# A change to a kernel

A Trainium2 kernel in raw Bass. Each change is traced through the code before it is run; then its result is given, and at the end why.

## The inputs

From the reference program:

~~~python
D_MODEL = 1024
BATCH = 1
SEQ = 256
DEPTH = 1
CTX_LEN = 256
GRID_W = 64
POOL_WINDOWS = (2, 4, 8, 16)
POOL_GROUPS = len(POOL_WINDOWS)
POOL_GROUP_DIM = 128
POOL_WIDTH = POOL_GROUPS * POOL_GROUP_DIM
GLA_HEADS = 4
GLA_DK = D_MODEL // 2
GLA_DV = D_MODEL
GLA_HK = GLA_DK // GLA_HEADS
GLA_HV = GLA_DV // GLA_HEADS
GLA_GATE_RANK = 16
GLA_GATE_NORMALIZER = 16.0
GLA_CHUNK = 64
N_BRANCHES = 2
IN_WIDTHS = (POOL_WIDTH, GLA_DK, GLA_DK, GLA_DV, GLA_DV, N_BRANCHES * D_MODEL, 2 * GLA_GATE_RANK)
IN_SPLITS = tuple(int(s) for s in np.cumsum(IN_WIDTHS)[:-1])
D_IN = int(sum(IN_WIDTHS))
N_GROUPS = 4
EXPERTS_PER_GROUP = 8
N_EXPERTS = N_GROUPS * EXPERTS_PER_GROUP
TOP_K_IN_GROUP = 2
D_EXPERT = D_MODEL // 2
MOD_CHUNKS = 6
EPS = 1e-6
DEPTH_2 = 2
HEAD_DIM = 64
N_MIXERS = 2
MOBA_HEADS = 16
MOBA_BLOCK = 256
MOBA_TOPK = 3
MOBA_Q_CHUNK = 32
DIL_GROUPS = ((128, 1), (512, 4), (2048, 16))
DIL_HEADS_PER_GROUP = 4
DIL_HEADS = DIL_HEADS_PER_GROUP * len(DIL_GROUPS)
def setup_inputs(seed=0):
    out = dict(first_inputs(seed))
    for name, value in second_inputs(seed + 1).items():
        if name != "x":
            out[name + "_2"] = value
    return out
def setup_inputs(seed=0):
    import zlib
    import numpy as np
    out = dict(_drawn_inputs(seed))
    spreads = {}
    factors = {'c_ctx': 3.33,
     'norm1_g': 3.456,
     'gla_a2_f': 3.613,
     'gla_a2_b': 3.747,
     'gla_onorm_g': 6.762,
     'pool_scale': 3.187,
     'router_grp_b': 64.0,
     'router_exp_b': 64.0,
     'norm2_g': 8.0}
    for name, (base, spread) in spreads.items():
        noise = np.random.default_rng([zlib.crc32(name.encode()), seed]).standard_normal(out[name].shape)
        drawn = base * np.exp(spread * noise) if base else spread * noise
        out[name] = jnp.asarray(drawn.astype(out[name].dtype))
    for name, factor in factors.items():
        out[name] = (out[name] * factor).astype(out[name].dtype)
    return out
~~~

## The kernel

This version passes the check below. Parts that the changes do not touch are left out, as marked.

~~~python
import numpy as np
import concourse.bass as bass
from concourse import mybir
from contextlib import ExitStack
P = 128
D = 1024
KT = D // P
T = 256
TT = T // P
CH = 64
NCH = T // CH
NH = 4
HV = 256
DK = NH * P
RANK = 16
# ... lines 16 to 19 left out
FF = 4096
# ... lines 21 to 31 left out
def constants():
# ... lines 33 to 43 left out
    for g, w in enumerate(WINDOWS):
        lo = np.clip(t % CH - w // 2, 0, CH)
        hi = np.clip(t % CH + w // 2, 0, CH)
# ... lines 47 to 56 left out
    at, cols, n = {}, [], 0
    for name, a in parts.items():
        a = np.asarray(a, np.float32)
        at[name] = (n, a.shape[1])
# ... lines 61 to 72 left out
CONST_AT, _ = constants()
# ... lines 74 to 88 left out
TURN = [("x", 0, "A"), ("x", 1, "V")]
for _j in range(EXPERTS_PER_TURN):
    TURN += [("up", _j, "V")] + [("w", 0, "A"), ("w", 1, "V")] * (_j == 0) + [("down", _j, "V")]
TURN_AT = {(kind, j): n for n, (kind, j, _) in enumerate(TURN)}
MODS = (0, 2, 1, 3)
# ... lines 94 to 103 stand in the diff
    for l in range(2):
        for i in range(len(PRODUCTS[l])):
            key = product_half(l, i)[:2]
            order += [key] * (key not in order)
        order += [(f"proj{l}", s) for s in range(2)]
        order += [(f"{kind}{l}", s) for s in range(FF // 512) for kind in ("ff_in", "ff_out")]
    return {key: n for n, key in enumerate(order)}
def bank_plan():
    order = [("vectors", 0, "V")]
# ... lines 113 to 136 left out
    for tt in range(TT):
        order += [("hT", 2 * tt, "A"), ("hT", 2 * tt + 1, "A"), ("router", tt, "A")]
    order += [("logits", 0, "V")]
    order += [("rank", 0, "V"), ("count", 0, "V")]
    order += [("moe", (turn, kind, j), o) for turn in range(TURNS) for kind, j, o in TURN]
# ... lines 142 to 148 stand in the diff
SLAB_AT = slab_plan()
_ORDER = bank_plan()
SLABS = list(SLAB_AT)
# ... lines 152 to 170 left out
NFF = FF // 256
PRE = [("w_in", s, u) for s in (2, 3, 1, 4, 0) for u in range(2)]
HALVES = [("w_in", s, u) for s in range(5, 11) for u in range(2)]
# ... lines 174 to 182 left out
HALF_AT = {key: n for n, key in enumerate(HALVES)}
WB, FB = 2, 3
# ... lines 185 to 196 left out
BANK_AT = {(name, i): n for n, (name, i, _) in enumerate(_ORDER)}
OWNER = [o for _, _, o in _ORDER]
def build(nc, a, out):
# ... lines 200 to 206 left out
    with ctx:
# ... lines 208 to 217 left out
        K1 = 1024
# ... lines 219 to 223 left out
        def at(o, *dims):
            n = int(np.prod(dims))
            assert o + n <= ARENA
            names = " ".join(f"x{i}" for i in range(len(dims)))
            v = arena[:, o:o + n] if o + n <= LOW else above[:, o - LOW:o - LOW + n]
            if len(dims) == 1:
                return v
            return v.rearrange(f"p ({names}) -> p {names}", **{f"x{i}": d for i, d in enumerate(dims)})
# ... lines 232 to 238 left out
        x_mod = at(32 * K1, KT, T)
# ... lines 240 to 267 left out
        eq, key, one, two, next_ = (at(44 * K1 + 768 + TT * NE * i, TT, NG, EG) for i in range(5))
# ... lines 269 to 285 left out
        dcol = at(17 * K1, TT, P)
        dcomb = at(17 * K1 + 256, T)
        def split_at(name, o, *dims):
# ... lines 289 to 296 stand in the diff
        w3lo = split_at("w3lo", 34 * K1, SLAB // 2)
        hres = at(20 * K1, TT, D)
        rsum_ = at(22 * K1, TT, D)
# ... lines 300 to 306 left out
        by_sin = at(35 * K1 + 512, 2, T)
        att = at(34 * K1, 3, TT, GROUP * HD)
        vt = at(36 * K1, 2, TT, GROUP * HD)
# ... lines 310 to 316 stand in the diff
        hidlo = split_at("hidlo", 45 * K1 + 512, HB, 2, T)
        hhi = split_at("hhi", 20 * K1, KT, T)
        hlo = split_at("hlo", 18 * K1, KT, T)
        chi = split_at("chi", 42 * K1, KT, T)
        clo = split_at("clo", 22 * K1, KT, T)
# ... lines 322 to 339 left out
        mod = sb("mod", [P, 2 * KT, 2])
# ... lines 341 to 381 left out
        bank_full = sem("bank_full")
        freed = {"V": sem("bank_freed_by_vector"), "A": sem("bank_freed_by_scalar")}
# ... lines 384 to 394 left out
        d_hT = sem("dense_tokens_ready")
        d_full = sem("dense_bank_full")
        d_act = sem("dense_scalar_done")
# ... lines 398 to 404 stand in the diff
        def freed_by(g):
            return freed[OWNER[g]], sum(o == OWNER[g] for o in OWNER[:g + 1])
        def moved(eng, name, i):
            eng.wait_ge(*freed_by(BANK_AT[name, i]))
        m0 = BANK_AT["moe", (0, "x", 0)]
# ... lines 410 to 415 left out
        def turn_moved(eng, it, kind, j, back=0):
# ... lines 417 to 420 left out
            eng.wait_ge(freed[o], it * per + before)
        def finished(h):
            name, s, u = HALVES[h]
            if h in SUMMED:
                return summed, SUMMED.index(h) + 1
            if h < MIXER_HALVES:
                mixer_use = {"gla_br": ("ygla", 2 * s + u), "w_in": ("g", 2 * (s - 5) + u) if s < 7 else ("gate", 2 * (s - 7) + u)}
                return bank_full, BANK_AT[mixer_use[name]] + 1
# ... lines 429 to 436 stand in the diff
            k, w = src.shape[1], src.shape[2]
            raw = view(SLAB_AT[name, s], k, w)
            if h in SUMMED:
# ... lines 440 to 450 left out
            hi, lo = (t[:, 0:k * w].rearrange("p (k n) -> p k n", k=k) for t in pair)
# ... lines 452 to 489 left out
        def product_bank(i):
            return acc[:, 0, 512 * (i % 2):512 * (i % 2) + 512]
# ... lines 492 to 510 left out
        def w_in(s):
# ... lines 512 to 536 left out
        def _(sp):
# ... lines 538 to 563 left out
            for (name, s), n in SLAB_AT.items():
# ... lines 565 to 619 left out
                elif s == looped:
                    def loads_of_turn(it):
                        for j in range(looped, looped + per):
                            what, before = slab_freed(moe0 + j - ring_)
# ... lines 624 to 647 left out
        def _(act):
# ... lines 649 to 653 left out
            def take(name, i):
                act.wait_ge(bank_full, BANK_AT[name, i] + 1)
                return bank_of(name, i)
# ... lines 657 to 672 left out
            def split_hi(h):
                if h >= len(HALVES):
                    return
                name, s, _ = HALVES[h]
                n = SLAB_AT[name, s]
                act.wait_ge(landed[SLOT_OF[n]], 16 * NTH[n])
                if PRIOR[h] is not None:
                    act.wait_ge(*finished(PRIOR[h]))
                raw, hi, _ = half_of(h)
                if rotates(h):
                    act.activation(in_half(hi, 0), of_half(raw, 0), ACT.Copy)
                    act.activation(in_half(hi, 1), of_half(raw, 1), ACT.Copy).then_inc(G["whi_ready"], 1)
                else:
                    act.activation(hi, raw, ACT.Copy).then_inc(G["whi_ready"], 1)
            def pre_hi(i):
                raw, hi, _ = pre_half(i)
                n = SLAB_AT[PRE[i][:2]]
                act.wait_ge(landed[SLOT_OF[n]], 16 * NTH[n])
                if i >= 2:
                    act.wait_ge(*pre_finished(i - 2))
                act.activation(hi, raw, ACT.Copy).then_inc(G["prehi_ready"], 1)
# ... lines 694 to 697 left out
            for n, (src, name) in enumerate(((ctok, "ctx"), (xtok, "x"))):
# ... lines 699 to 702 left out
                act.wait_ge(G["square_ready"], TT * n + TT)
                pair = slice(TT * n, TT * n + TT)
                act.activation(nstd[:, pair], nss[:, pair], ACT.Sqrt, bias=oeps[:, 0:1], scale=1.0 / D).then_inc(G["nstd_ready"], 1)
            for i in range(4):
                tt, q = divmod(i, 2)
                b = take("c_tiles", i).rearrange("p (k t) -> p k t", k=4)
                act.activation(cT[:, 4 * q:4 * q + 4, tt * P:(tt + 1) * P], b, ACT.Copy).then_inc(freed["A"], 1)
            def c_affine(q):
                act.wait_ge(G["mod_ready"], q + 1)
                for kt in range(4 * q, 4 * q + 4):
                    act.activation(c_mod[:, kt, :], cT[:, kt, :], ACT.Identity, bias=mod[:, kt, 1:2], scale=scale1[:, 1, kt:kt + 1]).then_inc(G["c_ready"], 1)
            def x_hi(q):
                v = slice(4 * q, 4 * q + 4)
                act.wait_ge(G["h_ready"], 4 * q + 4)
                act.activation(hhi[:, v, :], x_mod[:, v, :], ACT.Copy).then_inc(G["hhi_ready"], 1)
            def c_hi(q):
                v = slice(4 * q, 4 * q + 4)
                act.wait_ge(G["c_ready"], 4 * q + 4)
                act.activation(chi[:, v, :], c_mod[:, v, :], ACT.Copy).then_inc(G["chi_ready"], 1)
            moved(act, "c_tiles", 3)
# ... lines 723 to 729 stand in the diff
            mod_rows(1)
            mod_rows(3)
            c_affine(1)
            x_hi(1)
            c_hi(1)
            b = take("lr", 0)
            act.wait_ge(G["lr_ones"], 1)
            for j in (2, 3):
                p_ = slice(32 * j, 32 * j + RANK)
                act.activation(lrT[p_, :], b[p_, 0:T], ACT.Copy).then_inc(G["lr_part"], 1)
            for tt in range(TT):
                for j in range(4):
                    act.activation(ez[j // 2][:, 2 * (j % 2) + tt, :], take("z", (tt, j)), ACT.Abs).then_inc(G["abs_ready"], 1)
                if tt == 0:
                    pre_hi(2)
# ... lines 745 to 750 stand in the diff
            def value_tokens(i):
# ... lines 752 to 758 stand in the diff
            for i in range(4):
                d, hp = divmod(i, 2)
                b = take("cum", i).rearrange("p (h t) -> p h t", h=2)
                act.activation(dec[:, 0, d, 2 * hp:2 * hp + 2, :], b, ACT.Exp)
                ins = act.activation(dec[:, 1, d, 2 * hp:2 * hp + 2, :], b, ACT.Exp, scale=-1.0)
                ins.then_inc(freed["A"], 1)
            for i in range(4):
                d, tt = divmod(i, 2)
                act.activation(remc[:, d, tt, :], take("remc", i), ACT.Exp).then_inc(freed["A"], 1)
            act.wait_ge(G["L_ready"], 4)
# ... lines 769 to 784 left out
            def state(h):
                if h >= 2:
                    act.wait_ge(bank_full, BANK_AT["o", h - 2] + 1)
                act.activation(S0[:, h % 2, :, :], take("s0", h).rearrange("p (d v) -> p d v", d=2), ACT.Copy).then_inc(freed["A"], 1)
            state(0)
            for h in range(NH):
# ... lines 791 to 794 left out
                ins.then_inc(freed["A"], 1)
# ... lines 796 to 800 left out
            act.activation(orstd[:, :, :], oss[:, :, :], ACT.Sqrt, bias=oeps[:, 0:1], scale=1.0 / HV).then_inc(G["ostd_ready"], 1)
            split_hi(0)
            act.activation(utok[:, 0, :], take("u", 0), ACT.Copy).then_inc(freed["A"], 1)
            split_hi(1)
# ... lines 805 to 813 stand in the diff
                ins = act.activation(gates[:, 2 * i:2 * i + 2, :], b.rearrange("p (k t) -> p k t", k=2), ACT.Sigmoid)
                ins.then_inc(freed["A"], 1)
                if i == 1:
                    moved(act, "oT", 3)
                    act.activation(ghi, gT, ACT.Copy).then_inc(G["ghi_ready"], 1)
            for i in range(4):
                split_hi(12 + i + WB)
                act.wait_ge(G["z_ready"], i + 1)
                v = slice(2 * i, 2 * i + 2)
                act.activation(zhi[:, v, :], sq[:, v, :], ACT.Copy).then_inc(G["zhi_ready"], 1)
            for h in range(16 + WB, MIXER_HALVES):
                split_hi(h)
            def token_std(n, tt, src, dst, eps, bias=0.0):
                act.activation(dst, src, ACT.Square, bias=bias, accum_out=lss[:, tt:tt + 1]).then_inc(G["ssq_ready"], 1)
                act.wait_ge(G["ssq_ready"], TT * n + tt + 1)
                act.activation(lstd[:, tt:tt + 1], lss[:, tt:tt + 1], ACT.Sqrt, bias=oeps[:, eps:eps + 1], scale=1.0 / D).then_inc(G["lstd_ready"], 1)
# ... lines 830 to 876 left out
            for g in range(4):
                p_ = slice(32 * g, 32 * g + 32)
# ... lines 879 to 921 left out
            for l in range(2):
                h0 = HALF_AT[f"qkv{l}", 0, 0]
# ... lines 924 to 980 left out
                else:
# ... lines 982 to 998 left out
                    act.wait_ge(G["share_diff"], 1)
                    act.activation(share[:, :, 0:DIL_H], share[:, :, 0:DIL_H], ACT.Exp).then_inc(G["share_exp"], 1)
# ... lines 1001 to 1011 left out
                split_hi(hf)
                for tt in range(TT):
                    layer_std(2 * l + 1, tt)
                    x_high(2 * l + 1, 2 * tt)
                    x_high(2 * l + 1, 2 * tt + 1)
# ... lines 1017 to 1026 stand in the diff
                if l == 0:
                    split_hi(HALF_AT["qkv1", 0, 0])
                for tt in range(TT):
                    layer_std(2 * l + 2, tt)
# ... lines 1031 to 1036 left out
        def _(dve):
# ... lines 1038 to 1042 left out
            def take(name, i):
                dve.wait_ge(bank_full, BANK_AT[name, i] + 1)
                return bank_of(name, i)
# ... lines 1046 to 1048 left out
            def split_lo(h):
                if h >= len(HALVES):
                    return
                raw, hi, lo = half_of(h)
                dve.wait_ge(G["whi_ready"], h + 1)
                if rotates(h):
                    dve.tensor_tensor(in_half(lo, 0), of_half(raw, 0), in_half(hi.bitcast(F32), 0), ALU.subtract)
                    dve.tensor_tensor(in_half(lo, 1), of_half(raw, 1), in_half(hi.bitcast(F32), 1), ALU.subtract).then_inc(G["split_ready"], 1)
                else:
                    dve.tensor_tensor(lo, raw, hi.bitcast(F32), ALU.subtract).then_inc(G["split_ready"], 1)
            def pre_lo(i):
                raw, hi, lo = pre_half(i)
                dve.wait_ge(G["prehi_ready"], i + 1)
                dve.tensor_tensor(lo, raw, hi.bitcast(F32), ALU.subtract).then_inc(G["prelo_ready"], 1)
# ... lines 1063 to 1072 left out
            dve.tensor_copy(cols[:, :], b[:, 0:NVEC]).then_inc(freed["V"], 1)
# ... lines 1074 to 1084 left out
                dve.tensor_tensor(dst, b, dst, ALU.add).then_inc(freed["V"], 1)
# ... lines 1086 to 1090 left out
                    dve.tensor_scalar(src[:, tt, :], src[:, tt, :], nstd[:, TT * n + tt:TT * n + tt + 1], None, ALU.mult).then_inc(G["tn_ready"], 1)
# ... lines 1092 to 1094 left out
                dve.tensor_copy(xT[:, 4 * q:4 * q + 4, tt * P:(tt + 1) * P], b).then_inc(freed["V"], 1)
            def x_lo(q):
                v = slice(4 * q, 4 * q + 4)
                dve.wait_ge(G["hhi_ready"], q + 1)
                dve.tensor_tensor(hlo[:, v, :], x_mod[:, v, :], hhi[:, v, :].bitcast(F32), ALU.subtract).then_inc(G["hlo_ready"], 1)
            def c_lo(q):
                v = slice(4 * q, 4 * q + 4)
                dve.wait_ge(G["chi_ready"], q + 1)
                dve.tensor_tensor(clo[:, v, :], c_mod[:, v, :], chi[:, v, :].bitcast(F32), ALU.subtract).then_inc(G["clo_ready"], 1)
            for q in range(2):
# ... lines 1105 to 1108 left out
                for r in range(2):
                    ins = dve.scalar_tensor_tensor(scale1[:, r, v], mod[:, KT + 4 * q:KT + 4 * q + 4, r], 1.0, col("norm1_g", 4 * q, 4), ALU.add, ALU.mult)
                ins.then_inc(G["mod_ready"], 1)
                moved(dve, "x_tiles", 3)
                dve.wait_ge(G["mod_ready"], q + 1)
                for kt in range(4 * q, 4 * q + 4):
# ... lines 1115 to 1122 stand in the diff
            b = take("lr", 0)
            for j in range(2):
                p_ = slice(32 * j, 32 * j + RANK)
                if j == 1:
                    dve.wait_ge(G["lr_part"], 2)
                ins = dve.tensor_copy(lrT[p_, :], b[p_, 0:T])
            ins.then_inc(freed["V"], 1)
            for tt in range(TT):
                for j in range(4):
                    dve.wait_ge(G["abs_ready"], 4 * tt + j + 1)
                    dve.tensor_scalar(L[:, 2 * j + tt, :], take("z", (tt, j)), 0.0, None, ALU.min).then_inc(freed["V"], 1)
                if tt == 0:
                    pre_lo(2)
# ... lines 1136 to 1148 stand in the diff
            for d in range(2):
                o = CH - 1 if d == 0 else 0
                dve.tensor_copy(decay[:, d, :, :], dec[:, 0, d, :, :].rearrange("p h (n t) -> p h n t", n=NCH)[:, :, :, o])
                link(dve.tensor_tensor(dec[:, 1, d, :, :], dec[:, 1, d, :, :], kT, ALU.mult))
            moved(dve, "remc", 3)
            for i in range(2):
                dve.wait_ge(G["kc_done"], i + 1)
# ... lines 1156 to 1161 left out
            for i in range(2):
# ... lines 1163 to 1166 left out
                ins.then_inc(freed["V"], 1)
# ... lines 1168 to 1186 left out
                dve.tensor_tensor(dst, src, f.unsqueeze(3).to_broadcast([P, NH, f.shape[2], CH]), ALU.mult).then_inc(G["keys_ready"], 1)
# ... lines 1188 to 1194 left out
                dve.tensor_copy(full_[:, :, end, :], queries[:, :, end, :]).then_inc(G["keys_ready"], 1)
# ... lines 1196 to 1203 left out
            for h in range(NH):
                if h >= 2:
                    dve.wait_ge(bank_full, BANK_AT["o", h - 2] + 1)
                for d in range(2):
# ... lines 1208 to 1212 left out
                    dve.tensor_copy(cross[:, h % 2, d, far], b[:, d, far]).then_inc(freed["V"], 1)
                dve.wait_ge(v_step, n_step[0])
                for k in range(2):
                    dve.tensor_tensor(cross[:, h % 2, k, P * k:P * k + P], diagonal[:, 0, k, :], diagonal[:, 1, k, :], ALU.add).then_inc(G["cross_ready"], 1)
                dve.wait_ge(G["cross_ready"], 2 * h + 2)
# ... lines 1218 to 1220 left out
            dve.wait_ge(G["ostd_ready"], 1)
            link(dve.reciprocal(orstd[:, :, :], orstd[:, :, :]))
            for tt in range(TT):
                v = otok[:, tt, :].rearrange("p (h v) -> p h v", h=NH)
                dve.tensor_tensor(v, v, orstd[:, tt, :].unsqueeze(2).to_broadcast([P, NH, HV]), ALU.mult).then_inc(G["on_ready"], 1)
            split_lo(0)
            split_lo(1)
# ... lines 1228 to 1248 stand in the diff
                if s == 7:
                    dve.wait_ge(G["ghi_ready"], 1)
                    dve.tensor_tensor(glo, gT, ghi.bitcast(F32), ALU.subtract).then_inc(G["glo_ready"], 1)
            dve.wait_ge(bc2_in, 16)
            moved(dve, "mod_bc", 9)
            link(dve.scalar_tensor_tensor(bc_gain2, bc_gain2, 1.0, bc_n2, ALU.add, ALU.mult))
            moved(dve, "gate", 7)
            for i in range(4):
                b = take("ypool", i).rearrange("p (k t) -> p k t", k=2)
                ins = dve.tensor_tensor(sq[:, 2 * i:2 * i + 2, :], b, gates[:, 2 * i:2 * i + 2, :], ALU.mult)
                ins.then_inc(freed["V"], 1)
            def z_low(i):
                dve.wait_ge(G["zhi_ready"], i + 1)
                v = slice(2 * i, 2 * i + 2)
# ... lines 1263 to 1278 stand in the diff
                dve.wait_ge(G["lstd_ready"], TT * n + tt + 1)
                link(dve.reciprocal(lrstd[:, tt:tt + 1], lstd[:, tt:tt + 1]))
            def summed_tile(n, tt):
                if tt == 0:
                    dve.wait_ge(acc_full, n + 1)
                else:
                    last = ("w_o", 1, 1) if n == 0 else HALVES[HALF_AT[f"ff_in{n // 2}", 0, 0] - 1] if n % 2 else (f"ff_out{n // 2 - 1}", FF // 512 - 1, 1)
                    dve.wait_ge(*finished(HALF_AT[last]))
# ... lines 1287 to 1289 left out
            def residual_of_mixer(tt, q):
                f = half[q]
                link(dve.tensor_tensor(tmp[:, tt, f], acc[:, tt, f], bc_g1[:, f], ALU.mult))
                dve.tensor_tensor(xres[:, tt, f], tmp[:, tt, f], xres[:, tt, f], ALU.add).then_inc(G["x1_ready"], 1)
            def gained(tt, q, n):
                dve.wait_ge(G["x1_ready"], n)
# ... lines 1296 to 1299 left out
                    dve.scalar_tensor_tensor(h2tok[:, tt, f], tmp[:, tt, f], lrstd[:, tt:tt + 1], bc_sh2[:, f], ALU.mult, ALU.add).then_inc(G["ht_ready"], 1)
# ... lines 1301 to 1325 left out
            dve.tensor_tensor(gdiff, lgg, of_tiles(gm), ALU.subtract).then_inc(G["lg_diff"], 1)
# ... lines 1327 to 1333 left out
            dve.scalar_tensor_tensor(next_, one, -3.0e38, lge, ALU.mult, ALU.add).then_inc(freed["V"], 1)
# ... lines 1335 to 1342 left out
            dve.tensor_tensor(chosen[:, :, :].rearrange(by_group, g=NG), eq, of_groups(grp), ALU.mult).then_inc(G["chosen_ready"], 1)
            dve.tensor_tensor(m2, m2, m1, ALU.subtract).then_inc(G["lg_diff"], 1)
# ... lines 1345 to 1348 left out
                dve.tensor_tensor(pick.rearrange("p a (j s) -> p a j s", s=SLOTS), slots, at_, ALU.is_equal).then_inc(G["pick_ready"], 1)
# ... lines 1350 to 1357 left out
            dve.tensor_tensor(pos[:, :, 0:NE], rank, chosen[:, :, :], ALU.mult).then_inc(freed["V"], 1)
# ... lines 1359 to 1368 left out
            dve.tensor_tensor(comb[:, :, 0:NE].rearrange(by_group, g=NG), one, of_groups(grp), ALU.mult).then_inc(G["comb_ready"], 1)
# ... lines 1370 to 1373 left out
            dve.tensor_scalar(flag[:, :], n_over[:, 0:1], float(CAP), None, ALU.is_gt).then_inc(G["flag_ready"], 1)
# ... lines 1375 to 1380 left out
                    dve.tensor_copy(dst, b).then_inc(freed["V"], 1)
# ... lines 1382 to 1403 left out
                    dve.tensor_copy(dcol, over[:, :, bass.ds(e, 1)].to_broadcast([P, TT, P])).then_inc(G["dcol_ready"], 1)
# ... lines 1405 to 1412 left out
                        dve.tensor_tensor(v, v, dcomb.unsqueeze(1).to_broadcast([P, 2, T]), ALU.mult).then_inc(G["dsilu_scaled"], 1)
# ... lines 1414 to 1425 left out
                dve.tensor_tensor(xlo[:, 4 * q:4 * q + 4, tt * P:(tt + 1) * P], b, v, ALU.subtract).then_inc(freed["V"], 1)
# ... lines 1427 to 1430 left out
                    dve.scalar_tensor_tensor(hres[:, tt, f], acc[:, tt, f], lrstd[:, tt:tt + 1], fin_g[:, f], ALU.mult, ALU.mult).then_inc(G["ht_ready"], 1)
# ... lines 1432 to 1468 left out
            for l in range(2):
                h0 = HALF_AT[f"qkv{l}", 0, 0]
# ... lines 1471 to 1482 left out
                    dve.scalar_tensor_tensor(by_sin, b, scale, st, ALU.mult, ALU.mult).then_inc(G["rope_read"], 1)
                    dve.wait_ge(*rotated_by(l, i))
                    dve.tensor_tensor(dst[:, 0, :], by_cos[:, 0, :], by_sin[:, 1, :], ALU.subtract)
                    dve.tensor_tensor(dst[:, 1, :], by_cos[:, 1, :], by_sin[:, 0, :], ALU.add).then_inc(G["rot_ready"], 1)
                def masked(g, j):
# ... lines 1488 to 1491 left out
                    dve.tensor_tensor(sc[:, j, :], ring[:, j, 0:SC_W], masks[:, g if l else 0, :], ALU.add).then_inc(G["masked"], 1)
# ... lines 1493 to 1496 left out
                    dve.tensor_reduce(nmax[:, 1, h:h + 1], sc[:, j, P:SC_W], AX.X, ALU.max, negate=True).then_inc(G["max_ready"], 1)
# ... lines 1498 to 1507 left out
                    dve.tensor_tensor(by_head(att[:, g % 3, :, :]), src, f, ALU.mult).then_inc(G["scaled_ready"], 1)
# ... lines 1509 to 1516 left out
                def low(g):
# ... lines 1518 to 1520 left out
                    dve.tensor_tensor(attlo[:, v, :], b, atthi[:, v, :].bitcast(F32), ALU.subtract).then_inc(G["attlo_ready"], 1)
# ... lines 1522 to 1541 left out
                else:
# ... lines 1543 to 1568 left out
                    dve.tensor_tensor(grouped(f12), over_groups(least[:, :, :]), grouped(n12), ALU.subtract).then_inc(G["share_diff"], 1)
                    dve.wait_ge(G["exp_ready"], heads_before(1, 3))
                    dve.wait_ge(G["share_exp"], 1)
# ... lines 1572 to 1575 left out
                    for g in range(2):
                        dve.wait_ge(G["att_ready"], g + 1)
# ... lines 1578 to 1580 left out
                    dve.wait_ge(G["weighted_done"], groups_before(1, 2) + 1)
# ... lines 1582 to 1584 left out
                    split_lo(h1_ + 2)
                hf = HALF_AT[f"ff_in{l}", 0, 0]
                split_lo(hf)
                layer_norm(2 * l + 1, ln_mix, (ln_in[0], 32 * (l + 1)))
                for i in range(1, FB):
# ... lines 1590 to 1606 stand in the diff
                if l == 0:
                    split_lo(HALF_AT["qkv1", 0, 0])
                layer_norm(2 * l + 2, ln_mlp, (ln_in[1], 32 * (l + 1)))
                if l == 0:
                    split_lo(HALF_AT["qkv1", 0, 0] + 1)
        @block.tensor
        def _(pe):
            def bank(name, i):
                g = BANK_AT[name, i]
                if g >= RB:
                    pe.wait_ge(*freed_by(g - RB))
                return bank_of(name, i)
# ... lines 1619 to 1622 left out
            def full(ins):
                ins.then_inc(bank_full, 1)
            def done(ins):
                ins.then_inc(used, 1)
# ... lines 1627 to 1649 left out
            def weights(h):
                pe.wait_ge(G["split_ready"], h + 1)
                return half_of(h)[1:]
            def f_half(b, h, hi, lo, ks=KT):
                wh, wl = weights(h)
                for kt in range(ks):
                    for j in range(2):
                        m = slice(j * P, (j + 1) * P)
# ... lines 1658 to 1664 stand in the diff
                    if w is wl:
                        pe.wait_ge(G["split_ready"], h + 1)
                    for kt in range(KT):
                        if kt % 4 == 0 and x is xlo:
                            moved(pe, "xT", (n, 2 + kt // 4))
# ... lines 1670 to 1679 stand in the diff
            full(pe.transpose(b[:, 0:NVEC], rows[0:NVEC, :], ident[0:NVEC, 0:NVEC]))
            for n, (name, src) in enumerate((("c_tiles", ctok), ("x_tiles", xtok))):
                for i in range(4):
                    pe.wait_ge(G["tn_ready"], TT * n + i // 2 + 1)
                    turn(name, i, src, *divmod(i, 2))
            def mod_rows(s):
                if s == 0:
                    pe.wait_ge(G["scol_ready"], 1)
# ... lines 1688 to 1710 left out
            def t_columns(h, hi, lo, tt):
                wh, wl = weights(h)
# ... lines 1713 to 1723 left out
            def t_half(h, hi, lo, k0, first, last, f0, tiles=(0, 1), ready=None):
                wh, wl = weights(h)
# ... lines 1726 to 1754 left out
            def keys_x(u, passes, i):
                _, wh, wl = pre_half(u)
# ... lines 1757 to 1765 left out
            def t_pre(o, i, hi, lo, tt):
                u = PRE[i][2]
                _, wh, wl = pre_half(i)
                t_ = slice(tt * P, (tt + 1) * P)
                for k in range(KT // 2):
# ... lines 1771 to 1773 left out
                    ins = pe.matmul(o, lo[:, kt, t_], wh[:, k, :], start=False, stop=(kt == KT - 1), skip_group_check=True)
                return ins
            for s in MODS[:2]:
                mod_rows(s)
            for s in MODS[:2]:
# ... lines 1779 to 1786 stand in the diff
                mod_rows(s)
            for s in MODS[2:]:
                mod_cols(s)
            pe.wait_ge(G["clo_ready"], 1)
# ... lines 1791 to 1793 left out
            for kt in range(KT):
                pe.wait_ge(G["h_ready"], kt + 1)
                pe.wait_ge(G["c_ready"], kt + 1)
# ... lines 1797 to 1801 left out
            def gates_of(tt):
                moved(pe, "lr", 0)
                for j in range(4):
                    p_ = slice(32 * j, 32 * j + RANK + 1)
# ... lines 1806 to 1851 left out
            banks = [bank("qT", i) for i in range(2)]
            for u in range(2):
                pe.wait_ge(G["prelo_ready"], 4 + u + 1)
                _, wh, wl = pre_half(4 + u)
# ... lines 1856 to 1954 left out
            def z_ready(kt):
# ... lines 1956 to 2007 left out
            def experts(it, first, last=False):
# ... lines 2009 to 2039 left out
                for j in range(EXPERTS_PER_TURN):
# ... lines 2041 to 2070 left out
                    for i in range(2):
                        if not first or j or i:
                            pe.wait_ge(G["put_done"], it * 8 * EXPERTS_PER_TURN + (8 * j + 4 * i))
                        for g in range(4):
                            tt, p_ = (g + i) % 2, slice(32 * g, 32 * g + 32)
# ... lines 2076 to 2113 left out
            turned_tokens(1, hres)
            for l in range(2):
                h0 = HALF_AT[f"qkv{l}", 0, 0]
                def project(i, kt):
# ... lines 2118 to 2124 stand in the diff
                    wh, wl = weights(h0 + i) if kt == 0 else half_of(h0 + i)[1:]
                    b = product_bank(i)
                    for j in range(2):
                        o, first, last = b[:, j * T:(j + 1) * T], kt == 0 and j == 0, kt == KT - 1
# ... lines 2129 to 2136 left out
                    if kt == KT - 1:
                        ins.then_inc(G["projected"], 1)
                def scores(g):
                    pe.wait_ge(G["rot_ready"], 2 * groups_before(l, g) + 2)
                    if g:
                        pe.wait_ge(G["pT_ready"], heads_before(l, g))
# ... lines 2143 to 2145 left out
                    for tt, keys in ((0, P), (1, T)):
                        o = slice(P * tt, P * tt + keys)
                        for half in range(2):
                            for j in range(GROUP):
                                p_ = slice(32 * j, 32 * j + 32)
# ... lines 2151 to 2159 left out
                def weighted(g, j):
# ... lines 2161 to 2165 left out
                    b, p_ = output_bank(l), pT[g % 2 if l else 0][:, j, :]
# ... lines 2167 to 2181 left out
                def proj_step(g, tt, k):
                    if tt == 0 and k == 0:
                        pe.wait_ge(G["attlo_ready"], groups_before(l, g) + 1)
                    wh, wl = weights(h1_ + g) if tt == 0 and k == 0 else half_of(h1_ + g)[1:]
                    t_ = slice(tt * P, (tt + 1) * P)
                    hi, lo = atthi[:, 2 * g + k, t_], attlo[:, 2 * g + k, t_]
# ... lines 2188 to 2228 left out
                else:
# ... lines 2230 to 2248 left out
                    for g in range(2):
                        pe.wait_ge(G["pT_ready"], heads_before(1, 2) + 2 + g)
# ... lines 2251 to 2259 left out
                        for k in range(2):
                            proj_step(g, tt, k)
                    proj_last(2)
# ... lines 2263 to 2272 stand in the diff
                hidden_in(0)
                for i in range(1, NFF):
                    hidden_in(i)
                    if i < NFF - 1:
                        hidden_out(i - 1).then_inc(summed, 1)
                hidden_out(NFF - 2, (0,))
                hidden_out(NFF - 1, (0,))
                hidden_out(NFF - 2, (1,)).then_inc(summed, 1)
                i = NFF - 1
                t_columns(HALF_AT[f"ff_out{l}", i // 2, i % 2], hidhi[:, i % HB], hidlo[:, i % HB], 1).then_inc(summed, 1)
# ... lines 2283 to 2301 left out
~~~

## The check

Each version is built for the chip and then run in the instruction-level simulator with its race detector on. The run must end, and the outputs must be finite and agree with the reference within bounds. A version can fail by a data race, a semaphore race, a deadlock, NaN or inf, wrong values, a read of memory that it has not written, or a refusal by the build. The simulator fills memory that was never written with NaN and refuses most reads of bytes that still belong to an earlier tile. The race detector takes semaphore waits and drains, with what follows from them, as order. Queue order serves between TensorE's matmuls and transposes, except in the row-tile case below; on another engine it does not order a compute instruction's write after an earlier compute instruction's read, whatever the distance. It also counts as data races, when nothing orders them, two engines on one PSUM bank and 32-partition quadrant, reads included; two matmuls from different row tiles of one tiling mode into one bank and quadrant; and two Pool instructions in which different Q7 cores both read or both write the same 16 partitions, the cores being counted from each operand's start partition. A wait on an engine's compute instruction covers its earlier compute instructions. Most reads of SBUF or PSUM bytes last written under another tensor's name are refused, padding included.

## Change 1, to the kernel above

~~~diff
--- before.py
+++ after.py
@@ -94,10 +94,10 @@
 MIXER_SLOT = {("mod", 0): 2, ("mod", 2): 1, ("mod", 1): 6, ("mod", 3): 2, ("w_in", 2): 0, ("w_in", 3): 1, ("w_in", 1): 0,
               ("w_in", 4): 1, ("w_in", 0): 0, ("w_in", 5): 1, ("w_in", 6): 2, ("w_in", 7): 3, ("w_in", 8): 0, ("w_in", 9): 1,
               ("w_in", 10): 2, ("pool_br", 0): 3, ("gla_br", 0): 0, ("gla_br", 1): 1, ("w_o", 0): 2, ("w_o", 1): 3}
-MIXER_SLOT.update({("mod", s): 2 for s in range(4, 12)})
+MIXER_SLOT.update({("mod", s): 1 if s == 9 else 2 for s in range(4, 12)})
 def slab_plan():
     order = [("mod", 0), ("mod", 2), ("w_in", 2), ("mod", 1), ("mod", 3), ("w_in", 3), ("mod", 4), ("mod", 5), ("w_in", 1), ("mod", 6), ("w_in", 4), ("mod", 7), ("w_in", 0)]
-    order += [("mod", 8), ("w_in", 5), ("mod", 9), ("mod", 10), ("mod", 11)]
+    order += [("mod", 8), ("mod", 9), ("mod", 10), ("w_in", 5), ("mod", 11)]
     order += [("w_in", s) for s in range(6, 11)]
     order += [("pool_br", 0), ("gla_br", 0), ("gla_br", 1), ("w_o", 0), ("w_o", 1)]
     order += [("moe", s) for s in range(3 * NE)]
@@ -142,7 +142,7 @@
     order += [("xT", (0, i), "V") for i in range(4)]
     for l in range(2):
         order += [("xT", (2 * l + 1, i), "V") for i in range(4)]
-        order += [(f"ff{l}", i, "A") for i in range(FF // 256)]
+        order += [(f"ff{l}", (i, j), "V") for i in range(FF // 256) for j in range(2)]
         if l == 0:
             order += [("xT", (2, i), "V") for i in range(4)]
     return order
@@ -289,8 +289,8 @@
             t = nc.alloc_sbuf_tensor_at(name, [P, int(np.prod(dims))], F32R, offset=arena_at + 4 * o)
             names = " ".join(f"x{i}" for i in range(len(dims)))
             return t[:, :].rearrange(f"p ({names}) -> p {names}", **{f"x{i}": d for i, d in enumerate(dims)})
-        xhi = split_at("xhi", 18 * K1, KT, T)
-        xlo = split_at("xlo", 16 * K1, KT, T)
+        xboth = split_at("xboth", 16 * K1, 2, KT, T)
+        xlo, xhi = xboth[:, 0, :, :], xboth[:, 1, :, :]
         whi = split_at("whi", 24 * K1, WB, SLAB // 2)
         wlo = split_at("wlo", 28 * K1, WB, SLAB // 2)
         w3hi = split_at("w3hi", 36 * K1, SLAB // 2)
@@ -310,7 +310,8 @@
         rot = at(37 * K1, 2, 2, T)
         sc = at(44 * K1, GROUP, SC_W)
         masks = at(44 * K1 + 6 * SC_W, 3, SC_W)
-        hsq = at(32 * K1, 2, 512)
+        hsq = at(32 * K1, 2, 2, T)
+        hsum = at(33 * K1, 2, 2, T)
         squared = [at(45 * K1 + 512, D), at(42 * K1, D)]
         HB = 3
         hidhi = split_at("hidhi", 44 * K1, HB, 2, T)
@@ -398,7 +399,7 @@
         d_vec = sem("dense_hidden_ready")
         v_step = sem("vector_step")
         a_step = sem("scalar_step")
-        names = "x1_ready ssq_ready lstd_ready centred_sum ht_ready hid_ready hhi_ready hlo_ready chi_ready clo_ready prehi_ready prelo_ready pre_used kT_done kc_done kT_ready ghi_ready glo_ready zhi_ready zlo_ready abs_ready L_ready lr_ones whi_ready split_ready xhi_ready xlo_ready atthi_ready chosen_ready flag_ready pick_ready put_ready dcol_ready dsilu_scaled scol_zero scol_ready square_ready nstd_ready tn_ready mod_ready c_ready exp1_ready lr_part keys_ready cross_ready h_ready ez_ready ostd_ready on_ready z_ready lg_diff rexp_ready comb_ready ssq_half out_stored eps_ready ttok_ready gain_ready s1_ready hidT_ready put_done projected rope_read rot_ready value_ready scored masked max_ready exp_ready turned_done pT_ready weighted_done att_ready share_diff share_exp scaled_ready crossed_done attlo_ready".split()
+        names = "x1_ready ssq_ready lstd_ready centred_sum ht_ready hid_ready hsum_ready hsq_ready hhi_ready hlo_ready chi_ready clo_ready prehi_ready prelo_ready pre_used kT_done kc_done kT_ready ghi_ready glo_ready zhi_ready zlo_ready abs_ready L_ready lr_ones whi_ready split_ready xhi_ready xlo_ready atthi_ready chosen_ready flag_ready pick_ready put_ready dcol_ready dsilu_scaled scol_zero scol_ready square_ready nstd_ready tn_ready mod_ready c_ready exp1_ready lr_part keys_ready cross_ready h_ready ez_ready ostd_ready on_ready z_ready lg_diff rexp_ready comb_ready ssq_half out_stored eps_ready ttok_ready gain_ready s1_ready hidT_ready put_done projected rope_read rot_ready value_ready scored masked max_ready exp_ready turned_done pT_ready weighted_done att_ready share_diff share_exp scaled_ready crossed_done attlo_ready".split()
         G = {n: sem(n) for n in names}
         def bank_of(name, i):
             return ring[:, BANK_AT[name, i] % RB, :]
@@ -429,8 +430,7 @@
             l, i = int(name[-1]), 2 * s + u
             if name[:-1] == "qkv":
                 return G["projected"], l * len(PRODUCTS[0]) + h - HALF_AT[name, 0, 0] + 1
-            name = f"ff{l}"
-            return bank_full, BANK_AT[name, i] + 1
+            return bank_full, BANK_AT[f"ff{l}", (i, 1)] + 1
         def half_of(h):
             name, s, u = HALVES[h]
             src = slab_source(name, s)
@@ -723,7 +723,6 @@
             mod_rows(0)
             mod_rows(2)
             pre_hi(0)
-            x_hi(0)
             c_affine(0)
             c_hi(0)
             pre_hi(1)
@@ -745,6 +744,7 @@
             act.wait_ge(G["abs_ready"], 8)
             for half in range(2):
                 act.activation(ez[half], ez[half], ACT.Exp, scale=-1.0).then_inc(G["exp1_ready"], 1)
+            pre_hi(3)
             for half in range(2):
                 act.wait_ge(G["exp1_ready"], half + 1)
                 act.activation(ez[half], ez[half], ACT.Ln, bias=1.0).then_inc(G["ez_ready"], 1)
@@ -752,7 +752,6 @@
                 s, j = divmod(i, 4)
                 dst = (vx, vc)[j // 2]
                 act.activation(dst[:, j % 2, 512 * s:512 * s + 512], take("v", i), ACT.Copy).then_inc(freed["A"], 1)
-            pre_hi(3)
             mod_rows(4)
             value_tokens(0)
             value_tokens(1)
@@ -805,9 +804,11 @@
             act.activation(utok[:, 1, :], take("u", 1), ACT.Copy).then_inc(freed["A"], 1)
             for i in range(4):
                 b = take("g", i)
-                split_hi(i + WB)
+                if i < 3:
+                    split_hi(i + WB)
                 ins = act.activation(gT[:, 2 * i:2 * i + 2, :], b.rearrange("p (k t) -> p k t", k=2), ACT.Silu)
                 ins.then_inc(freed["A"], 1)
+            split_hi(3 + WB)
             for i in range(8):
                 b = take("gate", i)
                 split_hi(4 + i + WB)
@@ -1017,10 +1018,11 @@
                 for i in range(1, FB):
                     split_hi(hf + i)
                 for i in range(NFF):
-                    b = take(f"ff{l}", i)
-                    if NFF * l + i >= 2:
-                        act.wait_ge(G["hid_ready"], 3 * (NFF * l + i - 2) + 3)
-                    act.activation(hsq[:, i % 2, :], b, ACT.Relu).then_inc(freed["A"], 1)
+                    c = NFF * l + i
+                    act.wait_ge(G["hsq_ready"], c + 1)
+                    if i >= HB:
+                        act.wait_ge(*finished(HALF_AT[f"ff_out{l}", (i - HB) // 2, (i - HB) % 2]))
+                    act.activation(hidhi[:, i % HB, :, :], hsq[:, i % 2, :, :], ACT.Copy).then_inc(G["hid_ready"], 1)
                     for j in (2 * i + 2, 2 * i + 3):
                         if FB <= j < 2 * NFF:
                             split_hi(hf + j)
@@ -1115,8 +1117,10 @@
                     dve.tensor_scalar(x_mod[:, kt, :], xT[:, kt, :], scale1[:, 0, kt:kt + 1], mod[:, kt, 0:1], ALU.mult, ALU.add).then_inc(G["h_ready"], 1)
                 dve.wait_ge(G["h_ready"], 4 * q + 4)
                 if q == 0:
+                    dve.tensor_copy(hhi[:, v, :], x_mod[:, v, :]).then_inc(G["hhi_ready"], 1)
+                x_lo(q)
+                if q == 0:
                     pre_lo(0)
-                x_lo(q)
                 c_lo(q)
                 if q == 0:
                     pre_lo(1)
@@ -1136,13 +1140,13 @@
             for i in range(2):
                 dve.wait_ge(G["kT_done"], i + 1)
                 dve.tensor_copy(kT[:, 2 * i:2 * i + 2, :], kT_bank(i).rearrange("p (h t) -> p h t", h=2)).then_inc(G["kT_ready"], 1)
+            pre_lo(3)
             moved(dve, "z", (1, 3))
             for half in range(2):
                 dve.wait_ge(G["ez_ready"], half + 1)
                 for st in (2 * half, 2 * half + 1):
                     v = L[:, 2 * st:2 * st + 2, :]
                     dve.tensor_tensor(v, v, ez[half][:, 2 * (st % 2):2 * (st % 2) + 2, :], ALU.subtract).then_inc(G["L_ready"], 1)
-            pre_lo(3)
             mod_bc(4)
             dve.wait_ge(G["kT_ready"], 2)
             moved(dve, "cum", 3)
@@ -1228,21 +1232,23 @@
             for i in range(2):
                 ins = dve.tensor_copy(pooled[:, 2 * i:2 * i + 2, :], take("pool", i).rearrange("p (g t) -> p g t", g=2))
                 ins.then_inc(freed["V"], 1)
+            split_lo(WB)
             for i in range(2):
                 b = take("y1", i).rearrange("p (g t) -> p g t", g=2)
                 dve.tensor_scalar(y1[:, 2 * i, :], b[:, 0, :], col("pool_scale", 2 * i), None, ALU.mult)
                 ins = dve.tensor_scalar(y1[:, 2 * i + 1, :], b[:, 1, :], col("pool_scale", 2 * i + 1), None, ALU.mult)
                 ins.then_inc(freed["V"], 1)
-            for i in range(4):
-                split_lo(i + WB)
+            split_lo(1 + WB)
+            split_lo(2 + WB)
             for i in range(4):
                 tt, q = divmod(i, 2)
                 b = take("oT", i).rearrange("p (k r t) -> p k r t", k=2, r=2)
-                moved(dve, "g", 3)
+                moved(dve, "g", (1, 3)[q])
                 for r in range(2):
                     v = gT[:, 4 * q:4 * q + 4, tt * P:(tt + 1) * P].rearrange("p (k r) t -> p k r t", r=2)[:, :, r, :]
                     ins = dve.scalar_tensor_tensor(v, b[:, :, r, :], col("gla_onorm_g", r), v, ALU.mult, ALU.mult)
                 ins.then_inc(freed["V"], 1)
+            split_lo(3 + WB)
             for s in range(7, 11):
                 split_lo(4 + 2 * (s - 7) + WB)
                 split_lo(4 + 2 * (s - 7) + 1 + WB)
@@ -1263,16 +1269,14 @@
                 dve.tensor_tensor(zlo[:, v, :], sq[:, v, :], zhi[:, v, :].bitcast(F32), ALU.subtract).then_inc(G["zlo_ready"], 1)
             for i in range(4):
                 b = take("ygla", i).rearrange("p (k t) -> p k t", k=2)
-                split_lo(12 + i + WB)
                 v = gates[:, KT + 2 * i:KT + 2 * i + 2, :]
                 ins = dve.tensor_tensor(v, b, v, ALU.mult)
                 ins.then_inc(freed["V"], 1)
                 moved(dve, "ygla", i)
                 z = sq[:, 2 * i:2 * i + 2, :]
                 dve.tensor_tensor(z, z, v, ALU.add).then_inc(G["z_ready"], 1)
-                if i:
-                    z_low(i - 1)
-            z_low(3)
+                split_lo(12 + i + WB)
+                z_low(i)
             split_lo(16 + WB)
             split_lo(16 + 1 + WB)
             def rstd(n, tt):
@@ -1590,17 +1594,14 @@
                     split_lo(hf + i)
                 for i in range(NFF):
                     c = NFF * l + i
-                    moved(dve, f"ff{l}", i)
-                    v = hsq[:, i % 2, :]
-                    dve.tensor_tensor(v, v, v, ALU.mult).then_inc(G["hid_ready"], 1)
-                    if i >= HB:
-                        dve.wait_ge(*finished(HALF_AT[f"ff_out{l}", (i - HB) // 2, (i - HB) % 2]))
-                    dve.wait_ge(G["hid_ready"], 3 * c + 1)
-                    v3 = v.rearrange("p (k t) -> p k t", k=2)
-                    hi = hidhi[:, i % HB, :, :]
-                    dve.tensor_copy(hi, v3).then_inc(G["hid_ready"], 1)
-                    dve.wait_ge(G["hid_ready"], 3 * c + 2)
-                    dve.tensor_tensor(hidlo[:, i % HB, :, :], v3, hi.bitcast(F32), ALU.subtract).then_inc(G["hid_ready"], 1)
+                    s, v = hsum[:, i % 2, :, :], hsq[:, i % 2, :, :]
+                    for j in range(2):
+                        b = take(f"ff{l}", (i, j))
+                        dve.tensor_tensor(s[:, j, :], b[:, 0:T], b[:, T:2 * T], ALU.add).then_inc(freed["V"], 1)
+                    moved(dve, f"ff{l}", (i, 1))
+                    dve.scalar_tensor_tensor(v, s, 0.0, s, ALU.max, ALU.mult).then_inc(G["hsq_ready"], 1)
+                    dve.wait_ge(G["hid_ready"], 2 * c + 1)
+                    dve.tensor_tensor(hidlo[:, i % HB, :, :], v, hidhi[:, i % HB, :, :].bitcast(F32), ALU.subtract).then_inc(G["hid_ready"], 1)
                     for j in (2 * i + 2, 2 * i + 3):
                         if FB <= j < 2 * NFF:
                             split_lo(hf + j)
@@ -1658,7 +1659,16 @@
                         ins = three(b[:, j * T:(j + 1) * T], wh[:, kt, m], wl[:, kt, m], hi[:, kt, :], lo[:, kt, :],
                                     kt == 0 and j == 0, kt == ks - 1)
                 full(ins)
-            def first_half(b, h, n):
+            def pair_half(banks, h):
+                wh, wl = weights(h)
+                for j, b in enumerate(banks):
+                    m = slice(j * P, (j + 1) * P)
+                    for kt in range(KT):
+                        pe.matmul(b.rearrange("p (s t) -> p s t", s=2), wh[:, kt, m], xboth[:, :, kt, :], start=(kt == 0), stop=False,
+                                  skip_group_check=True)
+                        ins = pe.matmul(b[:, T:2 * T], wl[:, kt, m], xhi[:, kt, :], start=False, stop=(kt == KT - 1), skip_group_check=True)
+                    full(ins)
+            def first_half(bank_part, h, n, done):
                 _, wh, wl = half_of(h)
                 pe.wait_ge(G["whi_ready"], h + 1)
                 for w, x in ((wh, xhi), (wh, xlo), (wl, xhi)):
@@ -1670,10 +1680,11 @@
                         elif kt % 4 == 0 and w is wh:
                             pe.wait_ge(G["xhi_ready"], 4 * n + 2 + kt // 4 + 1)
                         for j in range(2):
-                            ins = pe.matmul(b[:, j * T:(j + 1) * T], w[:, kt, j * P:(j + 1) * P], x[:, kt, :],
-                                            start=(w is wh and x is xhi and kt == 0 and j == 0), stop=(w is wl and kt == KT - 1),
-                                            skip_group_check=True)
-                return ins
+                            o, opens = bank_part(j, x is xlo)
+                            ins = pe.matmul(o, w[:, kt, j * P:(j + 1) * P], x[:, kt, :], start=(w is wh and x is xhi and kt == 0 and opens),
+                                            stop=(w is wl and kt == KT - 1), skip_group_check=True)
+                            if w is wl and kt == KT - 1:
+                                done(j, ins)
             pe.wait_ge(ident_in, 16)
             pe.wait_ge(rows_in, 16 * len(VEC_ROWS))
             b = bank("vectors", 0)
@@ -1779,8 +1790,8 @@
                 mod_cols(s)
             kept_busy(acc[:, 1, 512:], 8, P)
             pe.wait_ge(G["prehi_ready"], 1)
-            for p_, (what, n) in enumerate(((G["hhi_ready"], 1), (G["prelo_ready"], 1), (G["hlo_ready"], 1))):
-                pe.wait_ge(what, n)
+            for p_, what in ((0, G["hhi_ready"]), (2, G["hlo_ready"]), (1, G["prelo_ready"])):
+                pe.wait_ge(what, 1)
                 for i in range(2):
                     keys_x(0, (p_,), i)
             for s in MODS[2:]:
@@ -2118,7 +2129,12 @@
                     kind, g = PRODUCTS[l][i]
                     if i == 0:
                         if kt == 0:
-                            first_half(product_bank(0), h0, 2 * l).then_inc(G["projected"], 1)
+                            def half_bank(j, low):
+                                return product_bank(0)[:, j * T:(j + 1) * T], j == 0
+                            def half_done(j, ins):
+                                if j:
+                                    ins.then_inc(G["projected"], 1)
+                            first_half(half_bank, h0, 2 * l, half_done)
                         return
                     if kt == 0 and i >= 2:
                         product_read(pe, l, i - 2)
@@ -2263,10 +2279,13 @@
                 turned_tokens(2 * l + 2, hres)
                 def hidden_in(i):
                     h = HALF_AT[f"ff_in{l}", i // 2, i % 2]
+                    banks = [bank(f"ff{l}", (i, j)) for j in range(2)]
                     if i == 0:
-                        full(first_half(bank(f"ff{l}", 0), h, 2 * l + 1))
+                        def bank_part(j, low):
+                            return banks[j][:, 0:T] if low else banks[j][:, T:2 * T], True
+                        first_half(bank_part, h, 2 * l + 1, lambda j, ins: full(ins))
                     else:
-                        f_half(bank(f"ff{l}", i), h, xhi, xlo)
+                        pair_half(banks, h)
                 def hidden_out(i, tiles=(0, 1)):
                     pe.wait_ge(G["hid_ready"], 3 * (NFF * l + i) + 3)
                     return t_half(HALF_AT[f"ff_out{l}", i // 2, i % 2], hidhi[:, i % HB], hidlo[:, i % HB], 0, i == 0, i == NFF - 1, 0, tiles)
~~~

### Trace

1. The hunks, in order:
- `MIXER_SLOT`, `slab_plan`: mod 9 goes to slab slot 1, and w_in 5 is loaded after mod 10.
- `bank_plan`: each ff half takes two banks `(i, j)`, owner V, where it took one with owner A.
- `xboth` joins xlo and xhi. `hsq` becomes [2,2,T] at 32K and `hsum` is new at 33K.
- Semaphores `hsum_ready` and `hsq_ready` are added. `finished` for ff names `(i, 1)`.
- ScalarE: x_hi(0) is removed, pre_hi(3) comes earlier, split_hi(3+WB) comes later. The ff loop now writes hidhi and increments `hid_ready`.
- VectorE: copies hhi for q=0, and pre_lo, split_lo and z_low move. The wait on `g` is narrowed per q. The ff loop sums two PSUM halves, squares, and writes hidlo.
- TensorE: `pair_half` is new, `first_half` takes callbacks, the key pass order changes, and `hidden_in` takes two banks. `hidden_out` is only context.

2. Slabs. Slot 1 now runs w_in 4, mod 9, w_in 5. Slot 2 runs mod 8, mod 10, mod 11. The load order keeps each slot's sequence. The code for `slab_freed` and for the mod consumers is left out, so only the order can be checked, and it shows no contradiction.

3. Space. xlo was at 16K and xhi at 18K, each KT*T = 2048 words. `xboth` at 16K has 4096 words and covers the same bytes, lo first. hsq is 2*2*256 = 1024 words, 32K to 33K, as before. hsum takes 33K to 34K. Next is `w3lo` at 34K, so these do not meet. The arena names around 32K are partly left out, but `x_mod` there is a view of the same arena and belongs to the early phase.

4. hhi on VectorE. Does `hhi_ready` have two unordered incrementers? VectorE's q=0 copy gives 1. ScalarE's x_hi(1) waits `h_ready` >= 8, whose increments 5 to 8 follow that copy on VectorE, and a wait on an engine's compute instruction covers its earlier compute instructions. `dve.wait_ge(G["h_ready"], 4 * q + 4)` precedes the copy, and x_lo(0) waits `hhi_ready` >= 1. Ordered.

5. Key passes. Before, pass 0 was paired with hhi, 1 with prelo, 2 with hlo. The new tuple keeps each pair and issues 0, 2, 1, matching VectorE's order x_lo(0) then pre_lo(0). Pass 0 stays first, so a start flag there still comes first. The body of `keys_x` is left out.

6. pre_hi(3)/pre_lo(3). ScalarE issues it after the Exp pair, VectorE after the kT copies. The Ln that VectorE later needs comes after pre_hi(3), and pre_hi(3) needs only the slab and product 1. No printed line makes product 1 depend on VectorE's L subtraction.

7. Mixer. For q=0 the code now waits for g 1. gT rows 0:4 are written by g 0 and g 1, and rows 4:8 by g 2 and g 3, so `(1, 3)[q]` covers each. ScalarE's order is split 2, 3, 4, then g 3, then split 5. VectorE's is split 2, y1, 3, 4, oT, 5. Both are ascending, so `whi_ready` counts match. In the ygla loop split_lo(14+i) needs ScalarE's split_hi(14+i), which is issued before its wait on z_ready i+1. z_low(i) then has z_ready i+1 already issued by VectorE. No cycle there.

8. PSUM groups in `pair_half`. The moving operand is 2*256 = 512 columns, and the output is 512 fp32, one bank. start at kt=0 clears the bank, and later matmuls accumulate. Columns 0:T hold wh*xlo; T:2T hold wh*xhi + wl*xhi. In `first_half`, as `hidden_in` calls it, each j has its own bank; start falls on xhi at kt=0, and the first xlo product finds clear bits in 0:T and overwrites. Correct by the Trainium skill's PSUM page, which has the flag clear bits over the whole bank and a later matmul overwrite where they are clear.

9. New VectorE operands: `dve.tensor_tensor(s[:, j, :], b[:, 0:T], b[:, T:2 * T], ALU.add)` has both inputs in `ring`, which is PSUM. The Trainium skill's PSUM page states that a VectorE instruction may take at most one tensor input from PSUM, and that with two trn2 reads the second as zeros with no error. This is a real fault on the chip: columns T:2T, the main product, would be lost. Whether the build refuses it is not shown by any printed line.

10. `hsum_ready` is never used, and that is harmless. `moved(dve, f"ff{l}", (i, 1))` waits both sums before the square reads s. `hsq_ready` reaches c+1, and ScalarE waits for that. hsq slot i%2 is rewritten at c+2, after VectorE's wait `hid_ready` >= 2(c+1)+1, which covers ScalarE's read at c. That closes the buffer reuse.

11. `hid_ready` now gets one increment from ScalarE (hidhi) and one from VectorE (hidlo) per c: 2c+1, then 2c+2. VectorE's wait `2 * c + 1` agrees. TensorE still has `pe.wait_ge(G["hid_ready"], 3 * (NFF * l + i) + 3)`. Could the larger count be met by later halves? For l=0:
- hidden_in(0), hidden_in(1), hidden_out(0): wait 3. c=1 on ScalarE gives 3. Passes.
- hidden_in(2), hidden_out(1): wait 6. c=2 complete gives 6. Passes.
- hidden_in(3), hidden_out(2): wait 9. Halves 0 to 3 give at most 8.

12. Can 9 arrive otherwise? The ninth increment is ScalarE's hidhi at c=4. It waits `hsq_ready` >= 5, which needs VectorE's `take("ff0", (4, j))`, filled by hidden_in(4). On TensorE hidden_in(4) stands behind hidden_out(2). The wait blocks TensorE's queue, so the bank is never filled. At c=3 ScalarE's extra wait is on ff_out 0, whose product precedes this point, so 8 is reached and the count stops. The passing code's three increments per c all came from the removed VectorE lines, matching its 3c+1 and 3c+2, so no left-out incrementer remains to supply the ninth.

13. Weighing. The stuck wait is certain on every schedule, in layer 0 at half 2, before any layer output exists. The two-PSUM-input add would give wrong values only if the run went on; it comes first only if the build refuses it. No race was found before that point. The forecast is a hang, with a build refusal as the chief alternative.

Verdict before the run: it deadlocks (chance of passing: 3 in 100).

### Result

The version was refused by the build.

~~~text
AssertionError: tensor_tensor: in0 and in1 cannot both be in PSUM; an instruction reads at most one non-scalar input from PSUM (copy one to SBUF first)
  line 2318, in kernel: build(nc, args, out)
  line 1038, in build: @block.vector
  line 1600, in _: dve.tensor_tensor(s[:, j, :], b[:, 0:T], b[:, T:2 * T], ALU.add).then_inc(freed["V"], 1)
~~~

## Trying a fix

Step 9 found this: line 1600's `in0` and `in1` are both halves of PSUM bank `b`. The repair stages one half in `s` and orders the add through `hsum_ready`. Steps 11 and 12 found the hidden hang, so TensorE's `hid_ready` count becomes two per half.

~~~diff
--- before.py
+++ after.py
@@ -1598,5 +1598,7 @@
                     for j in range(2):
                         b = take(f"ff{l}", (i, j))
-                        dve.tensor_tensor(s[:, j, :], b[:, 0:T], b[:, T:2 * T], ALU.add).then_inc(freed["V"], 1)
+                        dve.tensor_copy(s[:, j, :], b[:, 0:T]).then_inc(G["hsum_ready"], 1)
+                        dve.wait_ge(G["hsum_ready"], 2 * c + j + 1)
+                        dve.tensor_tensor(s[:, j, :], s[:, j, :], b[:, T:2 * T], ALU.add).then_inc(freed["V"], 1)
                     moved(dve, f"ff{l}", (i, 1))
                     dve.scalar_tensor_tensor(v, s, 0.0, s, ALU.max, ALU.mult).then_inc(G["hsq_ready"], 1)
@@ -2288,5 +2290,5 @@
                         pair_half(banks, h)
                 def hidden_out(i, tiles=(0, 1)):
-                    pe.wait_ge(G["hid_ready"], 3 * (NFF * l + i) + 3)
+                    pe.wait_ge(G["hid_ready"], 2 * (NFF * l + i) + 2)
                     return t_half(HALF_AT[f"ff_out{l}", i // 2, i % 2], hidhi[:, i % HB], hidlo[:, i % HB], 0, i == 0, i == NFF - 1, 0, tiles)
                 hidden_in(0)
~~~

The add now has one PSUM input, and `2 * c + j + 1` orders it after its copy. `freed` still follows both reads of the bank. A `hid_ready` count of 2c+2 cannot hide a missing `hidlo`, since ScalarE's next half waits for a later VectorE instruction. The remaining risk is what left-out lines keep at 33K, where `hsum` lies, and the moved mixer splits. A pass is likely. Chance of passing: 83 in 100.

The patched version passed the check.

The run confirms the two hunks together: the build accepts the operands and `hidden_out` gets its count. Neither was tested alone, and the patched version was not run on a chip. The patch cures the fault. It gives up the one-instruction sum: VectorE copies, waits on its own `hsum_ready`, then adds, holding each bank through both. ScalarE could make the copy instead, which would need its own order on `hsum`.

## Why change 1 failed

A VectorE instruction may take at most one tensor input from PSUM. The rule comes from the assertion, and the Trainium skill's PSUM page states the same limit. The builder checks operands while it traces the vector block, so no semaphore wait is ever executed.

The old loop obeyed the rule: ScalarE's Relu read the bank into `hsq`, and VectorE multiplied `v` by `v` in SBUF. No program came out of the refused version.

The trace in hindsight. Step 9 found the line and the rule, then said that whether the build refuses it "is not shown by any printed line". Step 13 ranked the hang first. The check's own list names refusal by the build as a way to fail. An operand check made by the builder comes before any wait can run, so a known operand violation of that kind should have ranked above a runtime count.

The hang of steps 11 and 12 is a sound second fault by count, but no run showed it. `hid_ready` gets two increments per half, so halves 0 to 3 give 8, while `hidden_out(2)` asks for 9. The patched version waits for `2 * (NFF * l + i) + 2`, which is 6 there.

Step 10 left the reuse of `hsum` by VectorE unargued. It closes: the wait `2 * c + 1` needs ScalarE's copy of half `c`, which waits for `hsq_ready` at `c + 1`, after the square has read `s`.

To carry over. When a change gives one VectorE instruction two tensor inputs, check which memory each of them is in; two slices of one PSUM bank count as two PSUM inputs, while a per-partition scalar operand does not count. Two PSUM inputs are refused while the kernel is built, so that fault ranks before any semaphore count that only matters when the program runs.
